# A change to a kernel

A Trainium2 kernel in raw Bass. Each change is traced through the code before it is run; then its result is given, and at the end why.

## The inputs

From the reference program:

~~~python
D_MODEL = 1024
BATCH = 1
SEQ = 256
DEPTH = 2
GRID_W = 64
CTX_LEN = 256
N_MIXERS = 3
MIX_CONV = 0
MIX_ATTN = 1
MIX_MLSTM = 2
NORM_EPS = 1e-6
FFN_HIDDEN = 2816
CONV_WIDTH = 3
ATTN_HEAD_DIM = 128
ATTN_Q_HEADS = D_MODEL // ATTN_HEAD_DIM
ATTN_KV_HEADS = 2
ATTN_GROUP = ATTN_Q_HEADS // ATTN_KV_HEADS
ATTN_Q_DIM = ATTN_Q_HEADS * ATTN_HEAD_DIM
ATTN_KV_DIM = ATTN_KV_HEADS * ATTN_HEAD_DIM
ATTN_QKV_DIM = ATTN_Q_DIM + 2 * ATTN_KV_DIM
Q_BLOCK = 128
ROPE_THETA = 10000.0
MLSTM_HEADS = 4
MLSTM_DV = D_MODEL // MLSTM_HEADS
MLSTM_DK = MLSTM_DV // 2
MLSTM_CHUNK = 64
MLSTM_KD = MLSTM_HEADS * MLSTM_DK
MLSTM_N_GATES = 4 * MLSTM_HEADS
MLSTM_KVG_DIM = MLSTM_KD + D_MODEL + MLSTM_N_GATES
MLSTM_IN_DIM = MLSTM_KVG_DIM + MLSTM_KD + D_MODEL
N_MEM = 256
D_MIX = D_MODEL
SB_HEADS = 8
SB_HEAD_DIM = (D_MIX // 2) // SB_HEADS
SB_WIDTH = SB_HEADS * SB_HEAD_DIM
SB_BLOCK = 128
RET_HEADS = 4
RET_HEAD_DIM = (D_MIX // 2) // RET_HEADS
RET_WIDTH = RET_HEADS * RET_HEAD_DIM
def setup_inputs(seed=0):
    out = dict(first_inputs(seed))
    for name, value in second_inputs(seed + 1).items():
        if name != "x":
            out[name + "_2"] = value
    return out
def setup_inputs(seed=0):
    import zlib
    import numpy as np
    out = dict(_drawn_inputs(seed))
    spreads = {}
    factors = {'attn_q_g': 6.551,
     'attn_k_g': 6.704,
     'mix_norm_2': 3.548,
     'sb_norm_2': 4.801,
     'ret_norm_2': 5.603,
     'xa_norm_2': 8.0,
     'mem_norm_2': 7.642,
     'peer_norm_2': 8.139,
     'final_norm_2': 32.161}
    for name, (base, spread) in spreads.items():
        noise = np.random.default_rng([zlib.crc32(name.encode()), seed]).standard_normal(out[name].shape)
        drawn = base * np.exp(spread * noise) if base else spread * noise
        out[name] = jnp.asarray(drawn.astype(out[name].dtype))
    for name, factor in factors.items():
        out[name] = (out[name] * factor).astype(out[name].dtype)
    return out
~~~

## The kernel

This version passes the check below. Parts that the changes do not touch are left out, as marked.

~~~python
from contextlib import ExitStack, contextmanager
import numpy as np
P = 128
D = 1024
KD = D // P
TOK = 256
F = 2816
KF = F // P
SLOTS = 4
MOD_UNITS = 144
MOD_TILE = [3, 0, 4, 5, 1, 6, 2, 7]
MOD_BY_PE, MOD_BY_DVE = (1, 4, 6), (0, 2, 3, 5, 7)
EARLY = 2 * KD
LATE_PAIRS = (MOD_UNITS - EARLY) // 2
JUNK = 5
UNIT = 1024
UNITS_1 = 4 * (2 * KF + 2 * KD * 2) + 24 + 8 + 12 + 8
UNITS_ROUTED = 28 + 8 + 8 + 16 + 8 + 16 + 4
UNITS_2 = UNITS_ROUTED + 2 * 128
UNITS = UNITS_1 + 2 * UNITS_2
HALF = KF // 2
# ... lines 22 to 24 left out
SBH, SBD = 8, 64
RH = 4
XH = 4
PH, PK, NK = 8, 16, 128
SPAN = 384
CTX, LAT = slice(0, TOK), slice(TOK, 2 * TOK)
# ... lines 31 to 35 left out
FILL_SQUARES, FILL_INVERSE = (7, 7), (3, 7)
# ... lines 37 to 41 left out
MIX_COLS = P * len(MIX_CONSTS) + 2 * TOK + RH * SPAN
V_MODB, V_NORMG, V_CONVK, V_QG, V_KG, V_C = 0, 288, 384, 408, 409, 410
VEC_COLS = 426
LAYER_VECS = 40
V_FINAL = 2 * LAYER_VECS
# ... lines 47 to 53 stand in the diff
    "head_summed": 3, "head_rooted": 2, "head_inverted": 2, "head_scaled": 2, "mean_ready": 1, "centred": 1, "mixed_ready": 1,
    "score_ready": 2 * XH, "max_ready": 2 * XH, "exp_ready": 2 * XH, "prob_ready": 2 * XH, "flipped": 2 * XH,
    "flip_copied": 2 * XH, "pv_ready": 2 * XH, "o_copied": 2 * XH,
    "best_ready": 1, "gate_exp": 1, "choice_ready": 1, "choice_flipped": 3, "picked_ready": 3,
# ... lines 58 to 65 stand in the diff
def tile_out(c):
    return c + 1 + 2 * max(0, (c - 1) // 4)
def scores_out(u, s):
    return query_tiles(u).stop + 2 * u + s + 1
class Tally:
    def __init__(self, name):
        self.name, self.n, self.loops = name, 0, []
    def at(self, n):
        value = n
        for reg, per in self.loops:
            value = reg * per + value
# ... lines 77 to 80 left out
    def value(self, ahead=0):
        return self.at(self.n + ahead)
# ... lines 83 to 97 left out
def two_blocks(nc, io):
# ... lines 99 to 103 left out
    with ctx:
        def sb(name, cols, dt=f32):
# ... lines 106 to 116 left out
        consts = sb("consts", CONST_COLS)
        vecs2 = sb("vecs2", VEC2_COLS)
        layer_vecs = sb("layer_vecs", LAYER_VECS)
        stats = sb("stats", 64)
# ... lines 121 to 127 stand in the diff
        region = raw_at + (nc.sbuf_base - raw_at + 255) // 256 * 256
        room = (nc.sbuf_usable_end - region) // 4
        class Area:
            def __init__(self, start, cols):
# ... lines 132 to 147 left out
        def arena(first=0):
# ... lines 149 to 182 left out
        x2 = area.take("x2", KD * TOK, k=KD)
        h2 = area.take("h2", KD * TOK, k=KD)
        squares2 = h2
        squares0 = arena(KD * TOK * 3).take("squares0", KD * TOK, k=KD)
        mixed_hi = area.take("mixed_hi", KD * TOK, f32r, k=KD)
        mixed_lo = area.take("mixed_lo", KD * TOK, f32r, k=KD)
# ... lines 189 to 199 left out
        stick = area.take("stick", SBH * SPAN)
# ... lines 201 to 212 left out
        x_q = area.take("x_q", KD * TOK, k=KD)
# ... lines 214 to 232 left out
        h2_hi = h2_area.take("h2_hi", KD * TOK, f32r, k=KD)
        h2_lo = h2_area.take("h2_lo", KD * TOK, f32r, k=KD)
# ... lines 235 to 257 left out
        after = P * len(MIX_CONSTS)
# ... lines 259 to 263 left out
        ps = [ps_pairs[n // 2][:, n % 2 * 512:(n % 2 + 1) * 512] for n in range(8)]
# ... lines 265 to 278 left out
        unit_used = sem("unit_used")
# ... lines 280 to 311 left out
        S = sems
# ... lines 313 to 316 left out
        def _(sp):
# ... lines 318 to 336 left out
            def stream_down(src, half):
                with repeat(sp, KD // 4, [unit], {"unit_used": 8}) as i:
                    for o in range(4):
                        for k0, nk in DOWN:
                            first = (half * HALF + k0) * P
# ... lines 342 to 408 left out
        def _(pool):
            T = tallies()
            all_t = list(T.values())
            def low_part(slot):
                col = slice(slot * UNIT, (slot + 1) * UNIT)
# ... lines 414 to 433 left out
        def _(pe):
# ... lines 435 to 438 left out
            def take():
                slot = unit.n % SLOTS
                pe.wait_ge(S["low_ready"], unit.next())
# ... lines 442 to 446 left out
            def project(out, rhs, nk=KD, k0=0, k_all=KD, ready=None):
                w = take()
                for k in range(nk):
                    if ready:
                        ready(k0 + k)
                    mm = product3(out, [part[:, k * P:(k + 1) * P] for part in w], rhs(k0 + k), k0 + k == 0,
                                  k0 + k == k_all - 1)
                mm.then_inc(unit_used, 1)
# ... lines 455 to 466 left out
            def pair(hi, lo):
                return lambda k: (hi[:, k, :], lo[:, k, :])
            def pair_rows(hi, lo):
                return lambda k, s: (hi[:, k, s * P:(s + 1) * P], lo[:, k, s * P:(s + 1) * P])
            def wait(name, k=1):
                pe.wait_ge(S[name], T[name].next(k))
# ... lines 473 to 479 stand in the diff
                                       ones[:, 0:1], start=(k == c == 0), stop=(k == KD - 1), skip_group_check=True)
                    return mm
                if gathered:
# ... lines 483 to 490 stand in the diff
                mm.then_inc(S["summed"], 1)
            def norm_scale(cols, alone=True, late=False):
                if alone and not late:
                    stay_busy(*FILL_INVERSE)
                wait("inverted")
                for c in range((cols.stop - cols.start) // P):
                    mm = pe.matmul(ps[7][:, c * P:(c + 1) * P], inverse_of[:, c:c + 1].to_broadcast([P, P]), ident,
                                   start=True, stop=True)
                mm.then_inc(S["scale_ready"], 1)
                if alone:
                    stay_busy(*((2, 6) if late else FILL_TILE[cols.stop - cols.start]))
            def norm(sq, cols):
                norm_sums(sq, cols)
                norm_scale(cols)
            def project_first(outs, rhs, per_tile=1):
                w = [take() for _ in outs]
                def parts(n, k):
                    return [part[:, k * P:(k + 1) * P] for part in w[n]], rhs[n](k)
                for k in range(KD // 2):
                    wait("normed", per_tile)
# ... lines 511 to 514 left out
                    wait("split")
# ... lines 516 to 518 left out
                T["normed"].next(per_tile * (KD - KD // 2))
                for n in range(len(outs)):
                    for k in range(KD // 2, KD):
                        if n == 0:
                            wait("split")
# ... lines 524 to 543 left out
            def down_tiles(cols):
                def hidden_tile(k):
                    if k in (0, HALF - 1):
                        pe.wait_ge(S["product_ready"], T["product_ready"].value(2 - (k == 0)))
                def tile(o, ready=None):
                    wait("residual_added")
                    for k0, nk in DOWN:
                        project(ps[4 + o % 2][:, 0:cols.stop - cols.start],
                                lambda k: (up_hi[:, k, cols], up_lo[:, k, cols]), nk, k0, HALF, ready)
                for o in range(4):
                    tile(o, None if o else hidden_tile)
                with repeat(pe, KD // 4 - 1, all_t, {"unit_used": 8, "residual_added": 4}):
                    for o in range(4):
                        tile(o)
            def out_tiles(rhs, n, ready=None):
# ... lines 559 to 565 stand in the diff
                if fresh:
                    project_first([ps[u][:, 0:t] for u in range(4)], [rhs] * 4)
# ... lines 568 to 574 stand in the diff
            def rows_to_sbuf(lhs, cols, token_tiles, between=None, bank=0):
                if T["evacuated"].n and bank == 0:
                    pe.wait_ge(S["evacuated"], T["evacuated"].value())
                project_rows([ps[bank + s][:, 0:cols] for s in range(token_tiles)], lhs, cols, between=between)
                T["evacuated"].next(token_tiles)
            def scores(items, q, k, nk, keys):
                def score(n):
                    h, qt = items[n]
# ... lines 583 to 586 left out
            def softmax_heads(items, score, scored, v, n_out, keys):
                key_tiles = keys // P
                def flip(n):
                    wait("prob_ready")
                    for kt in range(key_tiles):
                        mm = pe.transpose(ps[2 + n % 2][:, kt * P:(kt + 1) * P], probs[:, n % 2, kt * P:(kt + 1) * P], ident)
                    mm.then_inc(S["flipped"], 1)
                def weigh_values(n):
                    h = items[n][0]
                    wait("flip_copied")
                    if n >= 2:
                        wait("split")
                    for o in range(n_out):
                        for kt in range(key_tiles):
                            mm = pe.matmul(ps[4 + n % 2][:, o * P:(o + 1) * P], v(h, o, kt),
                                           probs_t[:, n % 2, kt * P:(kt + 1) * P], start=(kt == 0),
                                           stop=(kt == key_tiles - 1))
                    mm.then_inc(S["pv_ready"], 1)
                count = len(items)
                for n in range(count + 3):
                    if scored <= n < count:
                        score(n)
                    if n >= 3:
                        weigh_values(n - 3)
                    if 2 <= n < count + 2:
                        flip(n - 2)
                wait("split", 2)
# ... lines 614 to 718 left out
            whole = slice(0, TOK)
            norm_sums(squares0, whole)
            with repeat(pe, 2, all_t, PER_LAYER):
                norm_scale(whole, late=True)
                h, rows = pair(h2_hi, h2_lo), pair_rows(h2_hi, h2_lo)
# ... lines 724 to 742 left out
                for hd in range(SBH):
                    if hd >= 4:
                        wait("z_copied")
                    part = slice(hd % 2 * SBD, (hd % 2 + 1) * SBD)
# ... lines 747 to 758 left out
                for hd in range(SBH):
# ... lines 760 to 764 left out
                    col = hd * SPAN
# ... lines 766 to 778 left out
                for hd in range(SBH):
                    out = ps[4 + hd // 4][hd % 2 * SBD:(hd % 2 + 1) * SBD, hd // 2 % 2 * TOK:(hd // 2 % 2 + 1) * TOK]
                    v = lambda s: sb_v[:, s, hd * SBD:(hd + 1) * SBD]
                    col = hd * SPAN
# ... lines 783 to 787 left out
                for hd in range(RH):
                    out = ps[6 + hd // 2][:, hd % 2 * TOK:(hd % 2 + 1) * TOK]
                    v = lambda s: r_v[:, s, hd * HD:(hd + 1) * HD]
                    col = hd * SPAN
# ... lines 792 to 794 left out
                def sums_of_heads(col, per_tile):
                    wait("squared")
# ... lines 797 to 803 left out
                def scale_of_heads(col, per_tile, banks):
                    wait("head_inverted")
                    for c in range(4):
                        for s in range(2):
                            n = col + (2 * c + s) * per_tile
                            first = c % 2 * TOK + s * P
                            for h in range(per_tile):
                                rows = P // per_tile
# ... lines 812 to 826 left out
                keys_kept(6)
                memory_values(0, (4, 5))
                keys_kept(7)
                memory_values(1, (6, 0))
# ... lines 831 to 849 stand in the diff
                out_tiles(pair(x_o_hi, x_o_lo), TOK)
                norm(squares2, whole)
                pe.wait_ge(S["evacuated"], T["evacuated"].value())
                evacuated, split = T["evacuated"].n, T["split"].n + KD
                for u in range(4):
                    if u == 0:
                        project_first([ps[c][:, 0:TOK] for c in range(4)], [h] * 4)
                    for c in query_tiles(u)[4 * (u == 0):]:
                        pe.wait_ge(S["split"], T["split"].at(split + c - 3))
                        project(ps[c % 4][:, 0:TOK], h)
                    pe.wait_ge(S["split"], T["split"].at(split + 4 * u + 4))
# ... lines 861 to 918 left out
                wait("rows_copied", 2)
                for k in range(KD):
                    flip_rows(0, k)
                wait("rows_copied")
                for k in range(KD):
                    if k == KD // 2:
                        wait("row_copied")
                    mm = flip_rows(1, k)
                    if k % 2:
                        mm.then_inc(S["rows_flipped"], 1)
                T["residual_added"].next(KD // 2)
                for k in range(KD):
                    if k == 0:
                        stay_busy(4, 7)
                    if k % 2 == 0:
                        wait("squared")
# ... lines 935 to 937 left out
                mm.then_inc(S["summed"], 1)
            norm_scale(whole, alone=False)
        @block.scalar
        def _(act):
            T = tallies()
            all_t = list(T.values())
            def wait(name, k=1):
                act.wait_ge(S[name], T[name].next(k))
            def refill():
                n = T["unit_used"].n - 1
                slot, value = n % SLOTS, 16 * (n // SLOTS + 2)
                for reg, per in T["unit_used"].loops:
                    assert per % SLOTS == 0
                    value = reg * (per // SLOTS * 16) + value
                act.wait_ge(raw_full[slot], value)
                act.activation(high[:, slot * UNIT:(slot + 1) * UNIT], raw[:, slot * UNIT:(slot + 1) * UNIT], ACT.Copy)\
                    .then_inc(S["high_ready"], 1)
# ... lines 955 to 959 left out
            T["spread"].n = 2
            def square(x, sq, k, cols):
                act.activation(sq[:, k, cols], x[:, k, cols], ACT.Square).then_inc(S["squared"], 1)
# ... lines 963 to 979 stand in the diff
                n = (cols.stop - cols.start) // P
                act.activation(roots_of[:, 0:n], ps[6][:, 0:n], ACT.Sqrt, bias=eps, scale=1.0 / D).then_inc(S["rooted"], 1)
            def shift(layer, sub, streams):
                wait("vectors_ready")
                for k in range(KD):
                    for cols, stream in streams:
                        wait("scaled")
                        act.activation(h1_hi[:, k, cols], h1[:, k, cols], ACT.Identity,
                                       bias=mod_col(layer, sub, 0, k, stream)).then_inc(S["normed"], 1)
            def high_of(hi, whole=h2):
                for k in range(KD):
                    wait("scaled")
                    act.activation(hi[:, k, :], whole[:, k, :], ACT.Copy).then_inc(S["normed"], 1)
# ... lines 993 to 995 left out
            def late_load(slot, pair):
                act.wait_ge(S["late_used"], T["late_used"].value(1))
                act.dma_start(late_raw[:, slot * 2 * UNIT:(slot + 1) * 2 * UNIT], io["mod_late"][pair])\
                    .then_inc(S[f"late_full{slot}"], 16)
            def activate_tiles(n, func, t, late=None, last=False):
                def tile(f, pair):
# ... lines 1002 to 1004 left out
                    if pair is not None:
                        late_load((late + f + 1) % 2, pair + 1)
# ... lines 1007 to 1009 left out
                is_late = late is not None
                with repeat(act, n // 4, all_t, {"unit_used": 8, "product_ready": 4, "late_used": 16 * is_late}) as i:
                    for f in range(4):
# ... lines 1013 to 1020 stand in the diff
            def rows_to_sbuf(outs, units, bank=0):
                used(units)
                for s, out in enumerate(outs):
                    act.activation(out, ps[bank + s][:, 0:out.shape[-1]], ACT.Copy).then_inc(S["evacuated"], 1)
            def softmax_heads(items, scale, keys, out, n_out, ahead=None):
                def flip(n):
                    wait("flipped")
                    act.activation(probs_t[:, n % 2, 0:keys], ps[2 + n % 2][:, 0:keys], ACT.Copy)\
                        .then_inc(S["flip_copied"], 1)
                def result(n):
                    wait("pv_ready")
                    act.activation(out(*items[n]), ps[4 + n % 2][:, 0:n_out * P].rearrange("p (o t) -> p o t", o=n_out),
                                   ACT.Copy).then_inc(S["o_copied"], 1)
                def exponentials(n):
                    wait("max_ready")
                    act.activation(probs[:, n % 2, 0:keys], score_bank(n)[:, 0:keys], ACT.Exp,
                                   bias=stats[:, 2 + n % 2:3 + n % 2], scale=scale(n),
                                   accum_out=stats[:, 4 + n % 2:5 + n % 2]).then_inc(S["exp_ready"], 1)
                count = len(items)
                if ahead:
                    exponentials(0)
                    ahead()
                for n in range(count + 3):
                    if n >= 3:
                        result(n - 3)
                    if 2 <= n < count + 2:
                        flip(n - 2)
                    if n < count and not (ahead and n == 0):
                        exponentials(n)
# ... lines 1050 to 1056 left out
            act.activation(sum_row, ps[7][0:1, :], ACT.Copy).then_inc(S["row_kept"], 1)
            for s in range(SLOTS):
                act.wait_ge(raw_full[s], 16)
                act.activation(high[:, s * UNIT:(s + 1) * UNIT], raw[:, s * UNIT:(s + 1) * UNIT], ACT.Copy)\
                    .then_inc(S["high_ready"], 1)
# ... lines 1062 to 1103 left out
            for s in range(4):
                act.activation(av[:, s, :], ps[2 + s][:, 0:KVH * HD], ACT.Copy).then_inc(S["evacuated"], 1)
# ... lines 1106 to 1110 left out
            whole = slice(0, TOK)
            with repeat(act, 2, all_t, PER_LAYER) as layer:
# ... lines 1113 to 1131 left out
                for half in range(2):
                    wait("z_copied", 4)
                    part = slice(half * 4 * SPAN, (half + 1) * 4 * SPAN)
                    act.activation(soft[:, part], z[:, part], ACT.Abs).then_inc(S["act_step"], 1)
                    wait("act_step")
                    act.activation(soft[:, part], soft[:, part], ACT.Exp, scale=-1.0).then_inc(S["act_step"], 1)
                    wait("act_step")
                    act.activation(soft[:, part], soft[:, part], ACT.Ln, bias=1.0).then_inc(S["soft_ready"], 1)
                def memory_keys(c, bank):
                    wait("unit_used")
                    act.activation(x_k[:, c, :], ps[bank][:, 0:TOK], ACT.Copy).then_inc(S["evacuated"], 1)
                    refill()
                def memory_values(half, banks):
                    used(4)
                    for s, n in enumerate(banks):
                        act.activation(x_v[:, s, half * 512:(half + 1) * 512], ps[n][:, :], ACT.Copy)\
                            .then_inc(S["evacuated"], 1)
                for c in range(4):
# ... lines 1150 to 1157 stand in the diff
                for c in range(2):
                    ins = act.activation(squares2[:, 2 * c:2 * c + 2, :], ps[4 + c][:, :].rearrange("p (c t) -> p c t", c=2),
                                         ACT.Square)
                ins.then_inc(S["squared"], 1)
                for c in range(2):
                    act.activation(heads_o[:, 2 * c:2 * c + 2, :], ps[4 + c][:, :].rearrange("p (c t) -> p c t", c=2),
                                   ACT.Copy)
# ... lines 1165 to 1174 left out
                act.activation(squares2[:, 0:4, :], r_qk[:, 0:4, :], ACT.Square).then_inc(S["squared"], 1)
                memory_keys(6, 5)
                wait("head_summed", 2)
                act.activation(head_roots[:, 16:24], ps[0][:, 16:24], ACT.Sqrt, bias=eps, scale=1.0 / HD)\
                    .then_inc(S["head_rooted"], 1)
                memory_keys(7, 6)
# ... lines 1181 to 1190 stand in the diff
                def last_queries():
# ... lines 1192 to 1198 stand in the diff
                act.dma_start(x2_dram, x2).then_inc(S["x2_stored"], 16)
                high_of(h2_hi)
                for u in range(4):
                    for c in query_tiles(u):
                        wait("unit_used")
                        act.activation(p_q_hi[:, c, :], ps[c % 4][:, 0:TOK], ACT.Copy).then_inc(S["evacuated"], 1)
# ... lines 1205 to 1219 left out
                def spill(j, pair):
                    act.wait_ge(S["gelu_done"], T["gelu_done"].value())
                    act.dma_start(acts_dram[pair], acts_out[:, j % 4 - 1:j % 4 + 1, :]).then_inc(S[f"spilled{j // 2 % 2}"], 16)
# ... lines 1223 to 1233 left out
                act.activation(choice[:, 2, :], choice[:, 2, :], ACT.Exp).then_inc(S["gate_exp"], 1)
# ... lines 1235 to 1238 left out
                for a, out in ((2, gates_of[:, 0, :]), (0, picked[:, 1, :]), (1, picked[:, 0, :])):
                    wait("choice_flipped")
                    act.activation(out, ps[4 + a][:, 0:TOK], ACT.Copy).then_inc(S["picked_ready"], 1)
                def keep_spread(g, first):
                    wait("spread")
                    sums = ps_pairs[1 + g % 2][:, :].rearrange("p (q a n) -> p a n q", q=SPREAD, a=2)
                    act.activation(weight_of[:, :, bass.ds(first, SPREAD)], sums[:, 0], ACT.Copy).then_inc(S["spread_kept"], 1)
                def gate_high(g, first):
                    wait("rows_ready")
                    for q in range(SPREAD):
                        ins = act.activation(hot_gated[:, g % 2, q, 0, :], hot_rows[:, 0, q, :].bitcast(f32), ACT.Copy,
                                             scale=gates_of.bitcast(f32)[:, 0, bass.ds(first + q, 1)])
# ... lines 1251 to 1284 left out
        def _(dve):
            T = tallies()
            all_t = list(T.values())
            def wait(name, k=1):
                dve.wait_ge(S[name], T[name].next(k))
            def mark(ins):
                ins.then_inc(S["dve_step"], 1)
                T["dve_step"].next()
            def settle():
                dve.wait_ge(S["dve_step"], T["dve_step"].value())
            def hold():
                dve.memset(idle[:, 13:14], 0.0)
            def norm(x, h, cols, gains, done, split=None):
                wait("rooted")
                n = (cols.stop - cols.start) // P
                dve.reciprocal(inverse_of[:, 0:n], roots_of[:, 0:n]).then_inc(S["inverted"], 1)
                wait("scale_ready")
                for k in range(KD):
                    for c, g in gains(k):
                        dve.scalar_tensor_tensor(out=h[:, k, c], in0=x[:, k, c], scalar=g,
                                                 in1=ps[7][:, c.start - cols.start:c.stop - cols.start],
                                                 op0=ALU.mult, op1=ALU.mult).then_inc(S[done], 1)
                    if split and k >= 1:
                        split(k - 1)
                if split:
                    split(KD - 1)
            def gather(sq, k, cols):
                wait("squared")
                if 1 <= k < KD - 1:
                    settle()
                    mark(dve.tensor_tensor(sq[:, 0, cols], sq[:, 0, cols], sq[:, k, cols], ALU.add))
                if k == KD - 2:
                    settle()
                    dve.memset(idle[:, 11:12], 0.0).then_inc(S["gathered"], 1)
            def lower(lo, whole, hi):
                return dve.tensor_tensor(lo, whole, hi.bitcast(f32), ALU.subtract)
            def low_parts(units):
                for _ in range(units):
                    slot = T["high_ready"].n % SLOTS
                    col = slice(slot * UNIT, (slot + 1) * UNIT)
# ... lines 1325 to 1352 left out
            def add_tile(o, j, layer, sub, streams, x=x1):
                for c, stream in streams:
                    n0 = 0 if len(streams) == 1 else c.start
                    col = ((layer * 9 + sub * 3 + 2) * KD) * 2 + stream
# ... lines 1357 to 1360 left out
                ins.then_inc(S["residual_added"], 1)
# ... lines 1362 to 1367 left out
            def add_down_late(layer, sub, streams):
                pair = LATE_PAIRS - 1
# ... lines 1370 to 1379 left out
            def add_last(layer, sub, cols, streams, units, x=x1, sq=squares1):
                for o in range(KD):
                    wait("unit_used", units)
# ... lines 1383 to 1388 left out
            def late_sum(slot, u, stream):
                dve.wait_ge(S["late_used"], T["late_used"].next())
                dve.tensor_tensor_reduce(out=late_junk,
                                         in0=late_raw[:, (2 * slot + u) * UNIT:(2 * slot + u + 1) * UNIT], in1=cond_rows[:, stream, :],
                                         scale=1.0, scalar=0.0, op0=ALU.mult, op1=ALU.add,
                                         accum_out=mod_sums[:, 0, 2 * u + stream:2 * u + stream + 1])\
                    .then_inc(S["late_used"], 1)
            def late_end(pair):
                dve.wait_ge(S["late_used"], T["late_used"].value(1))
                c = pair * 4 + 2 * EARLY
                mark(dve.tensor_tensor(mod[:, bass.ds(c, 4)], mod_sums[:, 0, 0:4], vecs[:, bass.ds(c + V_MODB, 4)], ALU.add))
                settle()
            def late_sums(slot, pair):
                late_begin(slot)
                for u in range(2):
# ... lines 1404 to 1423 stand in the diff
                    wait("score_ready")
                    mark(dve.tensor_reduce(stats[:, n % 2:n % 2 + 1], score_bank(n)[:, 0:keys], AX.X, ALU.max, negate=True))
                    settle()
                    dve.tensor_scalar(stats[:, 2 + n % 2:3 + n % 2], stats[:, n % 2:n % 2 + 1], scale(n), None, ALU.mult)\
                        .then_inc(S["max_ready"], 1)
                def lower_result(n):
                    wait("o_copied")
                    hi, lo = parts(n)
                    lower(lo, ps[4 + n % 2][:, 0:n_out * P].rearrange("p (o t) -> p o t", o=n_out), hi)\
                        .then_inc(S["split"], 1)
                def normalise(n):
                    wait("exp_ready")
                    mark(dve.reciprocal(stats[:, 6 + n % 2:7 + n % 2], stats[:, 4 + n % 2:5 + n % 2]))
                    settle()
                    dve.tensor_scalar(probs[:, n % 2, 0:keys], probs[:, n % 2, 0:keys], stats[:, 6 + n % 2:7 + n % 2],
                                      None, ALU.mult).then_inc(S["prob_ready"], 1)
                for n in range(count + 3):
                    if n < count:
                        top_of(n)
                    if 1 <= n <= count:
                        normalise(n - 1)
                    if n >= 3:
                        lower_result(n - 3)
# ... lines 1447 to 1454 left out
            for half in range(2):
                c = 16 * half
                for u, s in enumerate(MOD_BY_DVE):
                    dve.wait_ge(mod_full[s], 16 * half + 16)
                    for stream in range(2):
                        n = (2 * u + stream) % JUNK
                        dve.wait_ge(S["mod_used_dve"], T["mod_used_dve"].next())
                        dve.tensor_tensor_reduce(out=mod_junk[:, n * UNIT:(n + 1) * UNIT],
                                                 in0=mod_raw[:, s * UNIT:(s + 1) * UNIT], in1=cond_rows[:, stream, :],
                                                 scale=1.0, scalar=0.0, op0=ALU.mult, op1=ALU.add,
# ... lines 1465 to 1491 left out
            def modulated(layer, sub, cols, streams):
                def split(k):
                    for c, stream in streams:
                        wait("normed")
                        ins = dve.scalar_tensor_tensor(out=h1_lo[:, k, c], in0=h1[:, k, c],
                                                       scalar=mod_col(layer, sub, 0, k, stream),
                                                       in1=h1_hi[:, k, c].bitcast(f32), op0=ALU.add, op1=ALU.subtract)
                    ins.then_inc(S["split"], 1)
# ... lines 1500 to 1502 left out
            def own_residual(k):
                T["residual_added"].next(k)
                dve.wait_ge(S["residual_added"], T["residual_added"].value(2))
# ... lines 1506 to 1559 left out
            def turn_queries(c, bank):
                part, tmp = q_heads[:, 2 * c:2 * c + 2, :], with_sin[:, c % 2]
# ... lines 1562 to 1567 left out
            def turn_keys(bank):
                part, tmp = qk[:, 4:6, LAT], qk_squares[:, 4, :].rearrange("p (g t) -> p g t", g=2)
# ... lines 1570 to 1607 left out
            whole = slice(0, TOK)
            def plain(x, parts, first, h=h2):
                def split(k):
                    wait("normed")
                    lower(parts[1][:, k, :], h[:, k, :], parts[0][:, k, :]).then_inc(S["split"], 1)
                T["scaled"].next(KD)
                norm(x, h, whole, lambda k: [(whole, layer_vecs[:, first + k:first + k + 1])], "scaled", split)
            with repeat(dve, 2, all_t, PER_LAYER) as layer:
# ... lines 1616 to 1621 left out
                wait("z_copied", SBH)
# ... lines 1623 to 1634 left out
                for half in range(2):
                    wait("soft_ready")
                    part = slice(half * 4 * SPAN, (half + 1) * 4 * SPAN)
# ... lines 1638 to 1640 left out
                    for hd in range(4 * half, 4 * half + 4):
                        dve.tensor_tensor(diag(soft, hd), diag(soft, hd), mask, ALU.mult).then_inc(S["stick_in"], 1)
                for c in range(4):
                    dve.tensor_tensor(r_qk[:, 2 * c:2 * c + 2, :], r_qk[:, 2 * c:2 * c + 2, :],
                                      turned[:, c * 512:(c + 1) * 512].rearrange("p (g t) -> p g t", g=2), ALU.add)\
                        .then_inc(S["head_ready"], 1)
# ... lines 1647 to 1655 stand in the diff
                ins.then_inc(S["broken"], 1)
                for hd in range(RH):
                    wait("ret_scored")
                    col = slice(hd * SPAN, (hd + 1) * SPAN)
                    dve.tensor_tensor(decayed[:, col], ps[hd][:, 0:SPAN], decay[:, col], ALU.mult)\
                        .then_inc(S["ret_decayed"], 1)
                wait("head_rooted")
                dve.reciprocal(head_inverse[:, 0:16], head_roots[:, 0:16]).then_inc(S["head_inverted"], 1)
# ... lines 1664 to 1680 left out
                dve.reciprocal(head_inverse[:, 16:24], head_roots[:, 16:24]).then_inc(S["head_inverted"], 1)
# ... lines 1682 to 1686 left out
                for c in range(4):
                    mark(dve.scalar_tensor_tensor(out=in_bank(ret_banks, c), in0=r_qk[:, c, :],
                                                  scalar=layer_vecs[:, 12 + c:13 + c], in1=in_bank(ret_banks, c),
                                                  op0=ALU.mult, op1=ALU.mult))
                settle()
                for rounded in (True, False):
                    for c in range(4):
                        mark(dve.tensor_tensor(mixed_hi[:, 4 + c, :] if rounded else in_bank(ret_banks, c),
                                               in_bank(ret_banks, c), r_g[:, c, :], ALU.mult))
                settle()
# ... lines 1697 to 1711 stand in the diff
                plain(x2, (h2_hi, h2_lo), 32)
                T["evacuated"].next(24 + 20)
                T["unit_used"].next(20)
                evacuated = T["evacuated"].n
                T["evacuated"].next(24)
                def split_queries(u):
                    for c in range(4 * u, 4 * u + 4):
                        dve.wait_ge(S["evacuated"], T["evacuated"].at(evacuated + tile_out(c)))
                        lower(p_q_lo[:, c, :], ps[c % 4][:, 0:TOK], p_q_hi[:, c, :]).then_inc(S["split"], 1)
# ... lines 1721 to 1780 left out
                total = stats[:, 16:32]
# ... lines 1782 to 1853 left out
                dve.tensor_copy(y_rows[:, 1, 512:D], ps[7][:, :]).then_inc(S["row_copied"], 1)
# ... lines 1855 to 1892 left out
        for col, s0, q0, n in ((0, 0, 0, TOK), (TOK, P, P, P)):
# ... lines 1894 to 1982 left out
~~~

## The check

Each version is built for the chip and then run in the instruction-level simulator with its race detector on. The run must end, and the outputs must be finite and agree with the reference within bounds. A version can fail by a data race, a semaphore race, a deadlock, NaN or inf, wrong values, a read of memory that it has not written, or a refusal by the build. The simulator fills memory that was never written with NaN and refuses most reads of bytes that still belong to an earlier tile. The race detector takes semaphore waits and drains, with what follows from them, as order. Queue order serves between TensorE's matmuls and transposes, except in the row-tile case below; on another engine it does not order a compute instruction's write after an earlier compute instruction's read, whatever the distance. It also counts as data races, when nothing orders them, two engines on one PSUM bank and 32-partition quadrant, reads included; two matmuls from different row tiles of one tiling mode into one bank and quadrant; and two Pool instructions in which different Q7 cores both read or both write the same 16 partitions, the cores being counted from each operand's start partition. A wait on an engine's compute instruction covers its earlier compute instructions. Most reads of SBUF or PSUM bytes last written under another tensor's name are refused, padding included.

## Change 1, to the kernel above

~~~diff
--- before.py
+++ after.py
@@ -47,7 +47,7 @@
 VEC2_COLS = V_FINAL + 8
 PER_LAYER = {
     "unit_used": UNITS_2, "mem_loaded": 16, "mix_loaded": 16, "x2_stored": 16, "x2_back": 16, "residual_added": 2 * KD + 4, "evacuated": 68,
-    "squared": 3 * KD + 2 + 4, "gathered": 2, "summed": 4, "rooted": 4, "inverted": 3, "scale_ready": 3, "normed": 4 * KD,
+    "squared": 3 * KD + 2 + 4, "gathered": 2, "summed": 4, "rooted": 4, "inverted": 4, "scale_ready": 4, "normed": 4 * KD,
     "z_ready": SBH, "z_copied": SBH, "soft_ready": 2, "stick_in": SBH, "stick_summed": SBH, "stick_arg": SBH,
     "stick_exp": SBH, "broken": 1, "broken_o": 1,
     "head_turned": 4, "head_ready": 4, "ret_scored": RH, "ret_decayed": RH, "ret_o": 1,
@@ -58,8 +58,8 @@
     "rows_ready": GROUPS, "hot_high": GROUPS, "hot_ready": GROUPS, "spread": GROUPS, "spread_kept": GROUPS, "spread_copied": GROUPS,
     "spilled0": 8 * PAIRS, "spilled1": 8 * PAIRS, "acts_back0": 8 * PAIRS, "acts_back1": 8 * PAIRS,
     "gelu_done": NK, "weighted": NK,
-    "rows_done": 1, "rows_copied": 3, "row_copied": 1, "rows_flipped": 4, "act_step": 4, "dve_step": 585, "high_ready": UNITS_2, "low_ready": UNITS_2,
-    "split": 4 * KD + 2 * XH + 16, "scaled": 3 * KD,
+    "rows_done": 1, "rows_copied": 3, "row_copied": 1, "rows_flipped": 4, "act_step": 4 + SBH, "dve_step": 575, "high_ready": UNITS_2, "low_ready": UNITS_2,
+    "split": 4 * KD + 2 * XH + 16, "scaled": 4 * KD,
 }
 def query_tiles(u):
     return range(4 * u + (u > 0), min(4 * u + 5, 16))
@@ -121,7 +121,7 @@
         mod_sums = sb("mod_sums", 4 * len(MOD_BY_DVE))[:, :].rearrange("p (b n) -> p b n", b=2)
         idle = sb("idle", 16)
         rms = sb("rms", 16)
-        roots_of, inverse_of, query_scale = rms[:, 0:4], rms[:, 4:8], rms[:, 8:10]
+        roots_of, inverse_of = rms[:, 0:4], rms[:, 4:8]
         heads = sb("heads", 48)
         head_roots, head_inverse = heads[:, 0:24], heads[:, 24:48]
         cond = sb("cond", 16)
@@ -473,7 +473,7 @@
             def stay_busy(n, bank):
                 for _ in range(n):
                     pe.matmul(ps[bank][:, P:2 * P], ident, ones, start=True, stop=True)
-            def norm_sums(sq, cols, gathered=True, alone=True):
+            def norm_sums(sq, cols, gathered=True):
                 def add(k):
                     for c in range((cols.stop - cols.start) // P):
                         mm = pe.matmul(ps[6][:, c:c + 1], sq[:, k, cols.start + c * P:cols.start + (c + 1) * P],
@@ -483,8 +483,7 @@
                     wait("gathered")
                     T["squared"].next(KD - 1)
                     add(0)
-                    if alone:
-                        stay_busy(*FILL_SQUARES)
+                    stay_busy(*FILL_SQUARES)
                 for k in ((KD - 1,) if gathered else range(KD)):
                     wait("squared")
                     mm = add(k)
@@ -559,7 +558,7 @@
                 for o in range(KD):
                     wait("residual_added")
                     project(ps[4 + o % 2][:, 0:n], rhs, ready=None if o else ready)
-            def to_sbuf(n, rhs, t, fresh=False, rows=0, between=None, ready=None):
+            def to_sbuf(n, rhs, t, fresh=False, rows=0, between=None):
                 if T["evacuated"].n:
                     pe.wait_ge(S["evacuated"], T["evacuated"].value(-rows))
                 first = T["evacuated"].n
@@ -568,7 +567,7 @@
                 for u in range(4 * fresh, n):
                     if u >= 4:
                         pe.wait_ge(S["evacuated"], T["evacuated"].at(first + u - 3))
-                    project(ps[u % 4][:, 0:t], rhs, ready=None if u else ready)
+                    project(ps[u % 4][:, 0:t], rhs)
                     if between:
                         between(u, first)
                 T["evacuated"].next(n)
@@ -831,19 +830,15 @@
                 pe.wait_ge(S["evacuated"], T["evacuated"].value(-2))
                 wait("mixed_ready")
                 out_tiles(pair(mixed_hi, mixed_lo), TOK)
+                norm(squares2, whole)
                 items = [(hd, qt) for hd in range(XH) for qt in range(2)]
                 score = scores(items, lambda hd, j, qt: x_q[:, 2 * hd + j, qt * P:(qt + 1) * P],
                                lambda hd, j: x_k[:, 2 * hd + j, :], 2, TOK)
-                def tile_scaled(k):
-                    wait("normed")
-                    wait("split")
-                def between_queries(u, first):
-                    if u == 1:
-                        norm_sums(squares2, whole, alone=False)
+                def first_scores(u, first):
                     if u >= 5:
                         pe.wait_ge(S["evacuated"], T["evacuated"].at(first + u))
                         score(u - 5)
-                to_sbuf(8, h, TOK, between=between_queries, ready=tile_scaled)
+                to_sbuf(8, h, TOK, fresh=True, between=first_scores)
                 pe.wait_ge(S["evacuated"], T["evacuated"].value())
                 softmax_heads(items, score, 3,
                               lambda hd, o, kt: x_v[:, kt, (2 * hd + o) * P:(2 * hd + o + 1) * P], 2, TOK)
@@ -963,17 +958,13 @@
             def squares(x, sq, cols):
                 for k in range(KD):
                     square(x, sq, k, cols)
-            def residual_squares(x, sq, cols, units, table=True, gained=None):
+            def residual_squares(x, sq, cols, units, table=True):
                 if table:
                     act.preload_act_table_set("sqrt_and_others")
                 for o in range(KD):
                     used(units)
                     T["residual_added"].next()
                     act.wait_ge(S["residual_added"], T["residual_added"].value(2))
-                    if gained:
-                        hi, gain_at = gained
-                        act.activation(hi[:, o, :], x[:, o, cols], ACT.Copy,
-                                       scale=layer_vecs[:, gain_at + o:gain_at + o + 1]).then_inc(S["normed"], 1)
                     square(x, sq, o, cols)
             def roots(cols):
                 wait("summed")
@@ -1013,8 +1004,8 @@
                         tile(f, i * 4 + (late + f) if is_late else None)
                 for f in range(n % 4):
                     tile(f, late + n // 4 * 4 + f if is_late else None)
-            def to_sbuf(outs, func=ACT.Copy, first=0):
-                for u, out in enumerate(outs, first):
+            def to_sbuf(outs, func=ACT.Copy):
+                for u, out in enumerate(outs):
                     wait("unit_used")
                     act.activation(out, ps[u % 4][:, 0:out.shape[-1]], func).then_inc(S["evacuated"], 1)
                     refill()
@@ -1150,8 +1141,10 @@
                     memory_keys(c, c)
                 for hd in range(SBH):
                     wait("stick_arg")
-                    act.activation(stick[:, hd * SPAN:(hd + 1) * SPAN], stick[:, hd * SPAN:(hd + 1) * SPAN], ACT.Exp)\
-                        .then_inc(S["stick_exp"], 1)
+                    part = stick[:, hd * SPAN:(hd + 1) * SPAN]
+                    act.activation(part, part, ACT.Relu, scale=-1.0).then_inc(S["act_step"], 1)
+                    wait("act_step")
+                    act.activation(part, part, ACT.Exp, scale=-1.0).then_inc(S["stick_exp"], 1)
                 memory_keys(4, 6)
                 act.preload_act_table_set("sqrt_and_others")
                 wait("broken_o")
@@ -1181,10 +1174,10 @@
                 memory_values(0, (4, 5))
                 memory_values(1, (6, 0))
                 T["evacuated"].next(12)
-                residual_squares(x2, squares2, whole, 1, table=False, gained=(h2_hi, 16))
-                to_sbuf([x_q[:, c, :] for c in range(2)])
+                residual_squares(x2, squares2, whole, 1, table=False)
                 roots(whole)
-                to_sbuf([x_q[:, c, :] for c in range(2, 4)], first=2)
+                high_of(h2_hi)
+                to_sbuf([x_q[:, c, :] for c in range(4)])
                 act.preload_act_table_set("exp_and_others")
                 to_sbuf([x_q[:, c, :] for c in range(4, KD - 1)])
                 T["evacuated"].next(8)
@@ -1192,7 +1185,7 @@
                     wait("unit_used")
                     act.activation(x_q[:, KD - 1, :], ps[(KD - 1) % 4][:, 0:TOK], ACT.Copy).then_inc(S["evacuated"], 1)
                     refill()
-                softmax_heads([(hd, qt) for hd in range(XH) for qt in range(2)], lambda n: query_scale[:, n % 2:n % 2 + 1], TOK,
+                softmax_heads([(hd, qt) for hd in range(XH) for qt in range(2)], lambda n: 256 ** -0.5, TOK,
                               lambda hd, qt: x_o_hi[:, 2 * hd:2 * hd + 2, qt * P:(qt + 1) * P], 2, last_queries)
                 residual_squares(x2, squares2, whole, 1)
                 roots(whole)
@@ -1404,20 +1397,11 @@
                     for stream in range(2):
                         late_sum(slot, u, stream)
                 late_end(pair)
-            def add_plain(parts=None, first=0):
-                def split(k):
-                    wait("normed")
-                    dve.scalar_tensor_tensor(out=parts[1][:, k, :], in0=x2[:, k, :], scalar=layer_vecs[:, first + k:first + k + 1],
-                                             in1=parts[0][:, k, :].bitcast(f32), op0=ALU.mult, op1=ALU.subtract)\
-                        .then_inc(S["split"], 1)
+            def add_plain():
                 for o in range(KD):
                     wait("unit_used")
                     dve.tensor_tensor(x2[:, o, :], ps[4 + o % 2][:, 0:TOK], x2[:, o, :], ALU.add)\
                         .then_inc(S["residual_added"], 1)
-                    if parts and o:
-                        split(o - 1)
-                    if parts and o == KD - 1:
-                        split(o)
                     gather(squares2, o, whole)
             def softmax_heads(count, scale, keys, parts, n_out):
                 def top_of(n):
@@ -1647,9 +1631,7 @@
                 for hd in range(SBH):
                     wait("stick_summed")
                     col = slice(hd * SPAN, (hd + 1) * SPAN)
-                    mark(dve.tensor_tensor(stick[:, col], ps[hd % 4][:, 0:SPAN], z[:, col], ALU.add))
-                    settle()
-                    dve.tensor_scalar(stick[:, col], stick[:, col], 0.0, None, ALU.min).then_inc(S["stick_arg"], 1)
+                    dve.tensor_tensor(stick[:, col], ps[hd % 4][:, 0:SPAN], z[:, col], ALU.add).then_inc(S["stick_arg"], 1)
                 for hd in range(SBH):
                     wait("stick_exp")
                     ins = dve.tensor_tensor(diag(stick, hd), diag(stick, hd), mask, ALU.mult)
@@ -1697,15 +1679,11 @@
                 for c in range(4):
                     ins = lower(mixed_lo[:, 4 + c, :], in_bank(ret_banks, c), mixed_hi[:, 4 + c, :])
                 ins.then_inc(S["mixed_ready"], 1)
-                add_plain((h2_hi, h2_lo), 16)
+                add_plain()
                 own_residual(KD)
-                wait("rooted")
-                mark(dve.reciprocal(query_scale, roots_of[:, 0:2]))
-                settle()
-                mark(dve.tensor_scalar(query_scale, query_scale, 256 ** -0.5, None, ALU.mult))
-                settle()
+                plain(x2, (h2_hi, h2_lo), 16)
                 T["unit_used"].next(8)
-                softmax_heads(8, lambda n: query_scale[:, n % 2:n % 2 + 1], TOK, lambda n: [part[:, n // 2 * 2:n // 2 * 2 + 2, n % 2 * P:(n % 2 + 1) * P]
+                softmax_heads(8, lambda n: 256 ** -0.5, TOK, lambda n: [part[:, n // 2 * 2:n // 2 * 2 + 2, n % 2 * P:(n % 2 + 1) * P]
                                                               for part in (x_o_hi, x_o_lo)], 2)
                 add_plain()
                 own_residual(KD)
~~~

### Trace

1. The diff, in order:
- `PER_LAYER`: `inverted` and `scale_ready` 3→4, `scaled` 3·KD→4·KD, `act_step` 4→12, `dve_step` 585→575.
- `query_scale`, a view of `rms[:, 8:10]`, goes.
- PE `norm_sums` loses `alone`; `to_sbuf` loses `ready`.
- PE: `norm(squares2, whole)` now stands right after `out_tiles` (banks 6, 7). Queries then use `fresh=True` (banks 0 to 3).
- ACT `residual_squares` loses `gained`; `high_of(h2_hi)` follows `roots`; `to_sbuf` loses `first`.
- ACT stick: Relu, then Exp, in place, with `act_step` between them.
- Softmax scale becomes the constant `256 ** -0.5` on ACT and DVE.
- DVE `add_plain` loses its split; `plain(x2, (h2_hi, h2_lo), 16)` replaces the reciprocal pair; the stick `min` goes.

2. Stick arithmetic. Old: exp(min(a, 0)). New: `Relu` with scale −1 gives max(−a, 0); `Exp` with scale −1 gives exp(−max(−a, 0)) = exp(min(a, 0)). For a=3 both give 1; for a=−2 both give exp(−2). The Trainium skill's ScalarE page says relu is filler in every table set, so the function exists beside exp. Values agree, and the exponent stays at or below 0.

3. Stick ordering. DVE for hd=0 writes `stick[0:384]` from `ps[0]` and `z`, and increments `stick_arg` on that same instruction. ACT waits for it, runs Relu with `act_step`+1, waits for `act_step`, then Exp with `stick_exp`+1. Hd=4 does the same on `ps[0]` again, hd=7 on `ps[3]`. Could PE refill bank hd%4 too early? The PE lines there are left out, but `stick_arg` still covers the PSUM read, being now on the reading instruction itself. DVE's mask multiply waits for `stick_exp`, covering both ACT writes and, through them, its own earlier write. Closed.

4. Counts. `act_step`: two per half, 4, plus one for each of 8 heads: 12. `dve_step`: 8 stick marks and 2 `query_scale` marks go: 585−10=575. `scaled`: one more norm of 8: 4·KD. `inverted` and `scale_ready` each gain one; `summed` and `rooted` were already 4, since the deferred norm had sums and roots. `normed`: 8 from `gained` replaced by 8 from `high_of`. `split`: 8 from `add_plain` replaced by 8 from `plain`. `squared` and `gathered` are unchanged. All agree with the table.

5. Waits on PE. `project_first` waits for `normed` 4 times and advances the tally by 4: 8. It waits for `split` 4 times with the first k half and 4 more with the second: 8. The removed `tile_scaled` consumed 8 and 8. `norm` consumes one `gathered`, 7+1 `squared` and one `inverted`. The later `T["split"].n + KD` base for the next projection therefore stays aligned.

6. Bank 6 before the evacuation wait. PE waits only for `evacuated.value(-2)` before `out_tiles`, leaving the reads of banks 6 and 0 by `memory_values(1, (6, 0))` open. The sums now precede `to_sbuf`'s full wait. Can `ps[6]` be written during ACT's read? `norm_sums` first waits for `gathered`; DVE issues that after waiting for ACT's `squared`, and ACT issues those after its bank 6 and 0 reads. A wait on an ACT compute instruction covers the earlier compute ones, so bank 6 is free. Bank 0 is covered again by `to_sbuf`'s wait.

7. Bank 7. `stay_busy(7, 7)` and `(3, 7)` write columns 128:256, then `norm_scale` writes 0:256. Earlier DVE work in bank 7 comes before the `lower` that increments `mixed_ready`, for which PE waited. DVE reads `ps[7]` after `scale_ready`. The fill tile's bank is left out; it is chosen by width and is the same `norm(squares2, whole)` call as the following norm. Whether or not scores use 6 or 7, `project_first` has waited for all 8 splits, and DVE issues its `scaled` reads of bank 7 before the last split. No overlap.

8. `squares2 = h2`. DVE's norm overwrites h2 in place of squares. PE's reads of squares end at `summed`, before `scale_ready`; DVE waits for the latter. DVE's own gather additions are settled before `gathered`. ACT's writes are covered through PE's `squared` wait. `h2_hi` is first rewritten after `scaled`, later than before; its older PE readers are behind `scale_ready`.

9. The next overwrite of h2: the second `residual_squares` writes tile 0 on ACT after ACT's own `high_of` read. Queue order does not serve there. The chain is ACT `normed` → DVE `wait("normed")` in split → later DVE `residual_added` → ACT's wait for it. DVE's `lower` reads are covered by the same increment. Closed for tile 0 as for tile 7.

10. Progress. After `rooted`, DVE inverts, PE spreads, and DVE scales tiles 0 and 1 before split(0) needs `normed`. ACT is in `high_of` by then, having passed `roots`. The four units that `project_first` takes fit SLOTS=4; their refills follow the 8 out-tile units in `residual_squares`, and Pool makes the low parts, independent of DVE's norm. No cycle.

11. Query evacuation. `to_sbuf` for c=0..3 reads banks 0..3; the next call, c=4..6, starts at u=0 and reads banks 0..2; `last_queries` reads bank 3. PE at u=4 waits for first+1, at u=7 for first+4. At u=5, 6, 7 it waits for first+u and scores 0, 1, 2 with the same query tiles as before.

12. Scaling. Formerly x2·gain was projected and each token's inverse root entered the softmax scale. Now h2 = x2·gain·inverse, with gain columns 16..23, and the scale is 1/16. DVE's bias is −max/16 and ACT's scale 1/16, the factor being a legal immediate on both; no printed line still names `query_scale`. Values match up to rounding.

13. Weighing: the riskiest new access is the `ps[6]` sum before the full evacuation wait, closed by `wait("gathered")` with DVE's `wait("squared")`. Next is h2 reuse, closed by `residual_added`. Left-out callers of removed keywords are a residual risk that no printed line supports. The forecast is that it passes.

Verdict before the run: it passes the check (chance of passing: 91 in 100).

### Result

The version passed the check. It also gave the right result on a Trainium2 chip.

## Why change 1 passed

A near version failed with a data race:

~~~text
PsumBankConflict: PSUM bank conflict (core 0): Activation READ(bank2) and the earlier DVE READ(bank2) both use PSUM bank 4, partitions 0-31, and nothing orders them: the earlier instruction is DVE instruction #1981 and engine Activation is only synchronized with DVE instructions through #1980.
Prior Instruction I-23412 : DVE TensorCopy wait:S[residual_added]>=R[DVE_tmp_23409] out=[dt.float32@x2_73_set:[[2048, 128], [1, 256]]] in=[dt.float32@bank2_set:[[1024, 128], [1, 256]]]  update:S[dve_step]++1
[cut]
~~~

From that version to this one (the hunks that bear on the fault; 11 others are left out):

~~~diff
--- before.py
+++ after.py
@@ -556,12 +555,9 @@
                     for o in range(4):
                         tile(o)
-            def out_tiles(rhs, n, ready=None, gained=False):
+            def out_tiles(rhs, n, ready=None):
                 for o in range(KD):
                     wait("residual_added")
-                    if gained and o >= 2:
-                        pe.wait_ge(S["split"], T["split"].value(o - 1))
-                        pe.wait_ge(S["squared"], T["squared"].value(o - 1))
                     project(ps[4 + o % 2][:, 0:n], rhs, ready=None if o else ready)
-            def to_sbuf(n, rhs, t, fresh=False, rows=0, between=None, ready=None):
+            def to_sbuf(n, rhs, t, fresh=False, rows=0, between=None):
                 if T["evacuated"].n:
                     pe.wait_ge(S["evacuated"], T["evacuated"].value(-rows))
@@ -834,18 +830,14 @@
                 pe.wait_ge(S["evacuated"], T["evacuated"].value(-2))
                 wait("mixed_ready")
-                out_tiles(pair(mixed_hi, mixed_lo), TOK, gained=True)
+                out_tiles(pair(mixed_hi, mixed_lo), TOK)
+                norm(squares2, whole)
                 items = [(hd, qt) for hd in range(XH) for qt in range(2)]
                 score = scores(items, lambda hd, j, qt: x_q[:, 2 * hd + j, qt * P:(qt + 1) * P],
                                lambda hd, j: x_k[:, 2 * hd + j, :], 2, TOK)
-                def tile_scaled(k):
-                    wait("normed")
-                    wait("split")
-                def between_queries(u, first):
-                    if u == 4:
-                        norm_sums(squares2, whole, alone=False)
+                def first_scores(u, first):
                     if u >= 5:
                         pe.wait_ge(S["evacuated"], T["evacuated"].at(first + u))
                         score(u - 5)
-                to_sbuf(8, h, TOK, between=between_queries, ready=tile_scaled)
+                to_sbuf(8, h, TOK, fresh=True, between=first_scores)
                 pe.wait_ge(S["evacuated"], T["evacuated"].value())
                 softmax_heads(items, score, 3,
@@ -974,11 +966,5 @@
                     T["residual_added"].next()
                     act.wait_ge(S["residual_added"], T["residual_added"].value(2))
-                    if gained:
-                        hi, gain_at = gained
-                        total = ps[4 + o % 2][:, 0:TOK]
-                        act.activation(hi[:, o, :], total, ACT.Copy, scale=layer_vecs[:, gain_at + o:gain_at + o + 1])                            .then_inc(S["normed"], 1)
-                        act.activation(sq[:, o, :], total, ACT.Square).then_inc(S["squared"], 1)
-                    else:
-                        square(x, sq, o, cols)
+                    square(x, sq, o, cols)
             def roots(cols):
                 wait("summed")
@@ -1187,9 +1175,10 @@
                 memory_values(1, (6, 0))
                 T["evacuated"].next(12)
-                residual_squares(x2, squares2, whole, 1, table=False, gained=(h2_hi, 16))
-                to_sbuf([x_q[:, c, :] for c in range(5)])
+                residual_squares(x2, squares2, whole, 1, table=False)
                 roots(whole)
+                high_of(h2_hi)
+                to_sbuf([x_q[:, c, :] for c in range(4)])
                 act.preload_act_table_set("exp_and_others")
-                to_sbuf([x_q[:, c, :] for c in range(5, KD - 1)], first=5)
+                to_sbuf([x_q[:, c, :] for c in range(4, KD - 1)])
                 T["evacuated"].next(8)
                 def last_queries():
@@ -1409,17 +1398,4 @@
                         late_sum(slot, u, stream)
                 late_end(pair)
-            def add_gained(parts, first):
-                for o in range(KD):
-                    wait("unit_used")
-                    total = ps[4 + o % 2][:, 0:TOK]
-                    dve.tensor_tensor(total, total, x2[:, o, :], ALU.add).then_inc(S["residual_added"], 1)
-                    own_residual(1)
-                    mark(dve.tensor_copy(x2[:, o, :], total))
-                    wait("normed")
-                    dve.scalar_tensor_tensor(out=parts[1][:, o, :], in0=total, scalar=layer_vecs[:, first + o:first + o + 1],
-                                             in1=parts[0][:, o, :].bitcast(f32), op0=ALU.mult, op1=ALU.subtract)\
-                        .then_inc(S["split"], 1)
-                for o in range(KD):
-                    gather(squares2, o, whole)
             def add_plain():
                 for o in range(KD):
@@ -1706,12 +1680,9 @@
                     ins = lower(mixed_lo[:, 4 + c, :], in_bank(ret_banks, c), mixed_hi[:, 4 + c, :])
                 ins.then_inc(S["mixed_ready"], 1)
-                add_gained((h2_hi, h2_lo), 16)
-                wait("rooted")
-                mark(dve.reciprocal(query_scale, roots_of[:, 0:2]))
-                settle()
-                mark(dve.tensor_scalar(query_scale, query_scale, 256 ** -0.5, None, ALU.mult))
-                settle()
+                add_plain()
+                own_residual(KD)
+                plain(x2, (h2_hi, h2_lo), 16)
                 T["unit_used"].next(8)
-                softmax_heads(8, lambda n: query_scale[:, n % 2:n % 2 + 1], TOK, lambda n: [part[:, n // 2 * 2:n // 2 * 2 + 2, n % 2 * P:(n % 2 + 1) * P]
+                softmax_heads(8, lambda n: 256 ** -0.5, TOK, lambda n: [part[:, n // 2 * 2:n // 2 * 2 + 2, n % 2 * P:(n % 2 + 1) * P]
                                                               for part in (x_o_hi, x_o_lo)], 2)
                 add_plain()
~~~

The easiest place to break is the hand-over of each output tile in banks 4 and 5. In `add_plain` DVE reads `ps[4 + o % 2]` once, in the add that writes `x2`, and that same instruction increments `residual_added`. ACT waits for it and then squares from `x2` in SBUF. PE refills the bank two tiles later, behind its own `wait("residual_added")`. No reader of the bank is left after the increment.

The near version broke this. Its `add_gained` increments `residual_added` on the add into `total`, then DVE reads `total` again in `mark(dve.tensor_copy(x2[:, o, :], total))`, which increments only `dve_step`. ACT, released by the add, reads the same `total`. The message names that copy as DVE #1981, with ACT synchronized only through #1980. The message supplies the rule, and the Trainium skill's PSUM page agrees: two engines on one bank and quadrant need an order, reads included.

The norm moved ahead of the queries also holds. PE writes `ps[6]` after `gathered`, which follows ACT's squares and so its earlier reads of banks 6 and 0. DVE overwrites `h2` only after `scale_ready`, behind PE's reads of the squares.

The trace in hindsight. Steps 6 and 8 decided it: the `gathered` chain frees bank 6 and `scale_ready` protects the squares held in `h2`. The recounts hold: 585−10=575 for `dve_step`, 4+8=12 for `act_step`, and waits at first+1 and first+4 for u=4 and u=7. The gap is that no step traced banks 4 and 5 between DVE's add, ACT and PE, the place the near version's message points at. Step 7 rested on left-out fill and DVE lines, step 10 on the left-out body of `used` and left-out Pool lines, and step 3 partly on left-out PE lines. The clean simulator run shows no race or hang there, and the chip run gave the right result.

To carry over. When a change alters which engines read a PSUM tile or which tile a square is taken from, check that the increment releasing the next engine sits on the last access to that bank or on a later compute instruction of the same engine, since a second read after it that nothing else orders is a conflict even against another read.
